# A change to a kernel

A Trainium2 kernel in raw Bass. Each change is traced through the code before it is run; then its result is given, and at the end why.

## The inputs

From the reference program:

~~~python
D_MODEL = 1024
BATCH = 1
SEQ = 256
DEPTH = 4
CHUNK = 64
N_MIXERS = 3
EPS = 1e-6
N_FOX = (DEPTH + 2) // 3
N_S5 = (DEPTH + 1) // 3
N_POOL = DEPTH // 3
FOX_HEADS = 16
FOX_HEAD_DIM = D_MODEL // FOX_HEADS
Q_BLOCK = 128
FOX_IN = 3 * D_MODEL + FOX_HEADS
FORGET_BIAS_CENTER = 3.0
S5_GROUP = 16
S5_GROUPS = D_MODEL // S5_GROUP
S5_STATE = 64
S5_DT_MIN = 1e-3
S5_DT_MAX = 1e-1
POOL_WINDOWS = (2, 4, 8, 16)
POOL_GROUPS = len(POOL_WINDOWS)
POOL_WIDTH = D_MODEL // POOL_GROUPS
D_FF = -(-8 * D_MODEL // (3 * 256)) * 256
F32 = jnp.float32
DEPTH_2 = 2
ROPE_BASE = 10000.0
LN_EPS = 1e-5
NEG = -1e30
RET_HEADS = 4
RET_DIM = 64
RET_W = RET_HEADS * RET_DIM
MLA_HEADS = 8
MLA_NOPE = 64
MLA_ROPE = 32
MLA_V = 64
MLA_Q_RANK = 256
MLA_KV_RANK = 128
MLA_W = MLA_HEADS * MLA_V
MLSTM_HEADS = 4
MLSTM_DIM = 64
MLSTM_W = MLSTM_HEADS * MLSTM_DIM
MLSTM_CONV = 4
MIX_W = RET_W + MLA_W + MLSTM_W
D_IN = sum(IN_SIZES)
D_FF_2 = 2816
N_EXPERTS = 8
TOP_K = 2
D_FF_EXPERT = 3584
def setup_inputs(seed=0):
    out = dict(first_inputs(seed))
    for name, value in second_inputs(seed + 1).items():
        if name != "x":
            out[name + "_2"] = value
    return out
def setup_inputs(seed=0):
    import zlib
    import numpy as np
    out = dict(_drawn_inputs(seed))
    spreads = {}
    factors = {'s5_a_re': 62.792,
     'pool_b': 7.781,
     'ret_gn_w_2': 28.514,
     'mla_q_norm_w_2': 8.0,
     'mla_kv_norm_w_2': 8.0,
     'mlstm_conv_b_2': 8.0,
     'mlstm_b_i_2': 8.0,
     'mlstm_gn_w_2': 8.0,
     'ln1_w_2': 3.332,
     'ln1_b_2': 3.355,
     'ln2_w_2': 3.801,
     'ln2_b_2': 3.406}
    for name, (base, spread) in spreads.items():
        noise = np.random.default_rng([zlib.crc32(name.encode()), seed]).standard_normal(out[name].shape)
        drawn = base * np.exp(spread * noise) if base else spread * noise
        out[name] = jnp.asarray(drawn.astype(out[name].dtype))
    for name, factor in factors.items():
        out[name] = (out[name] * factor).astype(out[name].dtype)
    return out
~~~

## The kernel

This version passes the check below. Parts that the changes do not touch are left out, as marked.

~~~python
from contextlib import ExitStack
import numpy as np
import concourse.bass as bass
from concourse import mybir
P = 128
S = 256
TT = S // P
D = 1024
KD = D // P
DEPTH1 = 4
N_HEADS = 16
HD = 64
D_FF = 2816
# ... lines 14 to 25 left out
NEG = -1e30
RING = 3
PROB_X = 23552
SLOT = 6144
FC = 256
NSUB = FC // P
CAP = 88
EW = 896
ET = EW // P
ET_A = 4
# ... lines 36 to 41 stand in the diff
ALU = mybir.AluOpType
ACT = mybir.ActivationFunctionType
F32 = mybir.dt.float32
BF16 = mybir.dt.bfloat16
# ... lines 46 to 49 left out
def constant_table():
# ... lines 51 to 56 left out
    chunk = np.where(q < (k // 64 + 1) * 64, 0.0, NEG)
    late["mla_mask"] = np.concatenate([chunk, np.zeros((P, P)), chunk], 1)
    up = np.where(q >= k, 0.0, NEG)
# ... lines 60 to 107 left out
    at, out, n = {}, [], 0
    for part in (early, late):
# ... lines 110 to 132 left out
        self.count = {}
# ... lines 134 to 140 left out
    def up(self, name, n=1):
        self.count[name] = self.count.get(name, 0) + n
        return self.value(name)
# ... lines 144 to 146 left out
        reg, adds, before, rounds = self.loops.pop()
# ... lines 148 to 159 left out
def build(nc, inp, table, out):
# ... lines 161 to 163 left out
    with ctx:
        def sb(name, shape, dt=F32):
            return ctx.enter_context(nc.sbuf_tensor(name, shape, dt))
        def sem(name):
            return ctx.enter_context(nc.semaphore(name))
        ring = sb("ring", [P, RING, SLOT])
# ... lines 170 to 177 left out
        arena = sb("arena", [P, ARENA])
# ... lines 179 to 184 left out
        ps = ctx.enter_context(nc.psum_tensor("ps", [P, 8, 512], F32))
# ... lines 186 to 217 left out
        v_rows = cv(TT, D)
# ... lines 219 to 221 left out
        cv = Carve()
        cv(TT, D)
        silu = cv(2, NSUB * S)
        hid = cv(2, NSUB * S)
# ... lines 226 to 237 stand in the diff
        v_g = cv(8, GPT, CK, C5)
        k_all = cv(8, CK, C5)
        uT = cv(8, S)
        b_zip = cv(C5 + G5 * 2 * C5)
        cv.at = 25616
        s5p = cv(12, G5)
        a_re, a_im, dt5, mag, phi_hi, phi_lo, k_re, k_im, t0, t1, t2, t3 = (s5p[:, i, :] for i in range(12))
# ... lines 245 to 273 left out
        rowv = arena[:, 15360:17408].rearrange("p (a n) -> p a n", a=2)
# ... lines 275 to 321 left out
        loaded = [sem(f"slot_loaded{i}") for i in range(RING)]
        released = [sem(f"slot_released{i}") for i in range(RING)]
# ... lines 324 to 328 left out
        x_part = sem("x_quarters_ready")
        z_ready = sem("normalised_rows_ready")
        norm_loaded = sem("norm_vectors_loaded")
        gate_scaled = sem("gate_scaled")
        t_ready = sem("weight_sums_ready")
# ... lines 334 to 340 stand in the diff
        full_dve = sem("psum_full_for_dve")
        drained_act = sem("act_drained_psum")
        drained_dve = sem("dve_drained_psum")
        act_to_dve = sem("act_result_for_dve")
        dve_to_act = sem("dve_result_for_act")
        dve_to_pe = sem("dve_result_for_pe")
        act_step = sem("act_step_done")
        dve_step = sem("dve_step_done")
        gate_full = sem("gate_full")
        up_full = sem("up_full")
        silu_ready = sem("silu_ready")
        hid_ready = sem("hidden_ready")
# ... lines 353 to 369 left out
        rows_loaded = sem("row_vectors_loaded")
# ... lines 371 to 379 left out
        PI = 3.1415925
        TWO_PI_HI, TWO_PI_LO = 6.28125, 2 * np.pi - 6.28125
        block = ctx.enter_context(nc.Block())
# ... lines 383 to 390 stand in the diff
            use = [0]
            sp.dma_start(x[:, :, :], inp["x"][0].rearrange("(t p) d -> p t d", p=P)).then_inc(x_loaded, 16)
            sp.dma_start(const[:, :], table[:, 0:n_early]).then_inc(const_loaded, 16)
            def slot_free():
                slot = use[0] % RING
                use[0] += 1
                if use[0] > RING:
                    sp.wait_ge(released[slot], t.up(f"released{slot}"))
                return slot
            def piece(w, c0, n, kt=KD):
                slot = slot_free()
                dst = ring[:, slot, 0:kt * n].rearrange("p (k n) -> p k n", n=n)
                src = w.rearrange("(k p) n -> p k n", p=P)[:, :, c0:c0 + n]
                cuts = [0, (kt + 2) // 3, (2 * kt + 2) // 3, kt] if kt > 2 else None
                if cuts:
                    for a, b in zip(cuts, cuts[1:]):
                        sp.dma_start(dst[:, a:b], src[:, a:b]).then_inc(loaded[slot], 16)
                else:
                    third = n // 4
                    for a, b in ((0, third), (third, 2 * third), (2 * third, n)):
                        sp.dma_start(dst[:, :, a:b], src[:, :, a:b]).then_inc(loaded[slot], 16)
            def chunk(gate, up, down, f0):
                slot = slot_free()
                for i, w in enumerate((gate, up)):
                    sp.dma_start(ring[:, slot, i * 2048:(i + 1) * 2048].rearrange("p (k n) -> p k n", n=FC),
                                 w.rearrange("(k p) n -> p k n", p=P)[:, :, bass.ds(f0, FC)]).then_inc(loaded[slot], 16)
                sp.dma_start(ring[:, slot, 4096:6144].rearrange("p (s n) -> p s n", n=D),
                             down[bass.ds(f0, FC), :].rearrange("(s p) n -> p s n", p=P)).then_inc(loaded[slot], 16)
            def ffn(key):
# ... lines 420 to 425 stand in the diff
                piece(w, 2048, 512)
                for c0 in (0, D, 512, D + 512):
                    piece(w, c0, 512)
                for c0 in (0, 512):
                    piece(inp["fox_w_out"][j], c0, 512)
            def s5():
                piece(inp["s5_w_in"][0], 0, 512)
                piece(inp["s5_w_in"][0], 512, 512)
                sp.wait_ge(taps_done, 1)
                for c0 in (0, D, 512, D + 512):
                    piece(inp["s5_w_glu"][0], c0, 512)
            def pool():
                piece(inp["pool_w"][0].rearrange("g c d -> (g c) d"), 0, S)
# ... lines 439 to 449 stand in the diff
                    piece(w, c0, n)
                piece(inp["mla_w_uq_2"][l], 0, 768, kt=2)
                piece(inp["mla_w_ukv_2"][l], 0, D, kt=1)
# ... lines 453 to 459 stand in the diff
                    for slot in PIECE_SLOTS[j]:
                        sp.wait_ge(released[slot], t.count[f"released{slot}"] + 1)
                else:
                    sp.wait_ge(z_ready, 4 * TT)
            def expert_stretch(gate, up, down, f0, first):
                def place(j):
                    if first:
                        place_free(j)
                    else:
                        sp.wait_ge(ex_released[j], t.up(f"ex_released{j}"))
                for j, (w, kh) in enumerate(((gate, 0), (up, 0), (gate, 1), (up, 1))):
# ... lines 471 to 479 left out
                sp.dma_start(pieces[5][:, 0:2 * D].rearrange("p (s n) -> p s n", n=D),
                             down[bass.ds(f0 + ET_A * P, 2 * P), :].rearrange("(p s) n -> p s n", s=2)).then_inc(ex_loaded[5], 16)
                sp.dma_start(pieces[5][:, 2 * D:3 * D], down[bass.ds(f0 + (ET - 1) * P, P), :]).then_inc(ex_loaded[5], 16)
            def moe_pass(b):
                for e in range(N_EXP):
                    gate, up, down = (inp[k][0, e] for k in ("moe_w_gate_2", "moe_w_up_2", "moe_w_down_2"))
                    done = 0
                    if b == e == 0:
                        expert_stretch(gate, up, down, 0, True)
                        done = 1
# ... lines 490 to 494 left out
            sp.wait_ge(overflow_ready, 1)
# ... lines 496 to 499 left out
            sp.wait_ge(out_ready, 1)
            sp.dma_start(out[0, 0:P, :], x[:, 0, :]).then_inc(out_stored, 16)
            sp.wait_ge(out_stored, 32)
        @block.scalar
        def _(act):
# ... lines 505 to 525 left out
            def then(ins):
                ins.then_inc(act_step, 1)
                act.wait_ge(act_step, t.up("act_step"))
# ... lines 529 to 548 left out
            def ffn(beside=None, fast=True):
                for c in range(N_CH):
                    par = t.count.get("gate_full", 0) % 2
                    t.up("gate_full")
                    act.wait_ge(gate_scaled, t.up("gate_scaled"))
                    g = gu[:, par, 0, :] if fast else silu[:, par, :]
                    act.activation(g, g, ACT.Silu).then_inc(silu_ready, 1)
                    if beside:
                        beside(c)
# ... lines 558 to 688 left out
            def turned_z(base, w, b, l):
                for j in (0, 2):
# ... lines 691 to 695 left out
                    last = drain(ins)
                return last
            def hybrid(l):
# ... lines 699 to 766 left out
                for c in range(4):
                    name, dst = ("ret_gn_w_2", c) if c < 2 else ("mlstm_gn_w_2", 4 + c)
# ... lines 769 to 866 left out
        def _(pe):
            t = Tally()
            use = [0]
            holder = {}
            def take():
                slot = use[0] % RING
                use[0] += 1
                pe.wait_ge(loaded[slot], t.up(f"loaded{slot}", 48))
                return slot
            def claim(*banks):
                for b in banks:
                    if b in holder:
                        pe.wait_ge(*holder.pop(b))
            def to_act(ins, *banks):
                ins.then_inc(full_act, 1)
                tk = (drained_act, t.up("drained_act"))
# ... lines 883 to 885 left out
            def to_dve(ins, *banks):
                ins.then_inc(full_dve, 1)
                tk = (drained_dve, t.up("drained_dve"))
                for b in banks:
                    holder[b] = tk
                return tk
            done_with = []
            def release(slot):
                done_with.append(slot)
            def carry(ins):
                if done_with:
                    ins.then_inc(released[done_with.pop()], 1)
                return ins
            def to_x(ins, part, bank):
                ins.then_inc(full_dve, 1)
                holder[bank] = (x_part, 4 * t.count["ver"] - 7 + part)
# ... lines 902 to 912 left out
            def rows(o, lhs, i, w, c0, n, kt=KD, k0=0, waits=()):
                for k in range(kt):
                    for first, tk in waits:
                        if k == first:
                            pe.wait_ge(*tk)
# ... lines 918 to 938 left out
            def xT_ready(tks):
                for tk in tks[2:]:
                    pe.wait_ge(*tk)
# ... lines 942 to 954 left out
            def scale_cols(b):
                pe.wait_ge(dve_to_pe, t.up("dve_to_pe"))
                claim(b)
                return to_dve(pe.matmul(ps[:, b, 0:S], lhsT=cst("ones"), rhs=r_diag[:, :, :].rearrange("p i n -> p (i n)"),
                                        start=True, stop=True), b)
            def turn_z(base):
                tks = []
                for i in range(TT):
                    pe.wait_ge(z_ready, t.up("z_ready"))
                    for j in range(4):
                        claim(base + j)
                        for kk in range(2):
                            k = 2 * j + kk
                            ins = pe.transpose(ps[:, base + j, (kk * TT + i) * P:(kk * TT + i + 1) * P],
                                               x[:, i, k * P:(k + 1) * P], ident)
                            if k == i == 0:
                                carry(ins)
# ... lines 972 to 978 stand in the diff
                h_par = h_of(t.count["hid_ready"] % 2)
                w = ring[:, slot, 4096:6144].rearrange("p (s n) -> p s n", n=D)
                def one(s, i, h):
                    return pe.matmul(ps[:, 4 + 2 * i + h, :], lhsT=h_par[:, s * S + i * P:s * S + (i + 1) * P],
                                     rhs=w[:, s, h * 512:(h + 1) * 512], start=(c == s == 0),
                                     stop=(c == N_CH - 1 and s == NSUB - 1), skip_group_check=True)
                if c < N_CH - 1:
                    for s in range(NSUB):
                        for i in range(TT):
                            for h in range(2):
                                ins = one(s, i, h)
                    ins.then_inc(released[slot], 1)
                    return
                t.up("ver")
                for h in range(2):
# ... lines 994 to 1003 stand in the diff
                slots = []
                for c in range(N_CH + 1):
                    if c < N_CH:
                        if c >= 4:
                            pe.wait_ge(turned_kept, c - 3)
                        par = (t.up("chunk") - 1) % 2
                        slot = take()
                        slots.append(slot)
                        claim(2 * par, 2 * par + 1)
                        for half, full in ((0, gate_full), (1, up_full)):
                            w = ring[:, slot, half * 2048:(half + 1) * 2048].rearrange("p (k n) -> p k n", n=FC)
                            for s in range(NSUB):
                                ins = feats(ps[:, 2 * par + half, s * S:(s + 1) * S], w, s * P, P, xT,
                                            waits=waits if c == half == s == 0 else ())
                            ins.then_inc(full, 1)
                        if c == 0:
                            scale_cols(4)
                    if c >= 1:
                        pe.wait_ge(hid_ready, t.count["hid_ready"] + 1)
# ... lines 1023 to 1081 stand in the diff
                    slot, w = wslot(512)
                    for i in range(TT):
                        b = 2 * c + i
                        claim(b)
                        to_x(rows(ps[:, b, :], mixT, i, w, 0, 512, waits=waits if b == 0 else ()), b, b)
                    release(slot)
            def fox(j):
# ... lines 1089 to 1091 left out
                to_dve(feats(ps[0:16, 7, 0:S], w, 512, 16, xT, waits=[(0, waits[1]), (4, waits[3])]), 7)
# ... lines 1093 to 1124 left out
                pe.wait_ge(dve_to_pe, t.up("dve_to_pe"))
# ... lines 1126 to 1195 left out
            def s5():
                waits = raw_xT((0, 1, 2, 3))
                for c in range(2):
                    slot, w = wslot(512)
                    for m in range(4):
# ... lines 1201 to 1207 left out
                        if m % 2 == 1:
                            tk = to_dve(ins, b)
# ... lines 1210 to 1213 left out
                for j in range(GPT):
# ... lines 1215 to 1222 left out
                    if j % 2:
                        tk = (to_act, to_dve)[j // 2 % 2](ins, j // 2)
# ... lines 1225 to 1293 left out
            def pool():
# ... lines 1295 to 1298 left out
                for j in range(4):
                    claim(j)
                    mix = cst(f"pool{WINDOWS[j]}")
                    for kk in range(2):
                        k = 2 * j + kk
                        o = ps[:, j, kk * S:(kk + 1) * S]
                        ins = pe.matmul(o, lhsT=xn[:, 0, k * P:(k + 1) * P], rhs=mix[:, 0:S], start=True, stop=False,
                                        skip_group_check=True)
# ... lines 1307 to 1325 left out
            def attend(pairs, scores, v_of, ahead=None, behind=None, bank=lambda h: 6 + h % 2, of_pair=None):
                pt = {}
                for i in range(pairs + 3):
# ... lines 1329 to 1344 left out
                    if i >= 3:
# ... lines 1346 to 1356 left out
                        old_tk, tk = (tk if h else None), to_dve(ins, b)
# ... lines 1358 to 1378 left out
            def hybrid(l, waits):
# ... lines 1380 to 1385 left out
                tk = to_act(ins, 4, 5)
# ... lines 1387 to 1532 left out
                slots = [wslot(512) for _ in range(2)]
# ... lines 1534 to 1564 left out
            def moe_pass(nth):
# ... lines 1566 to 1590 left out
                def sweep(j, kh, b0, frees, full):
# ... lines 1592 to 1594 left out
                    for f in range(ET):
                        w_f = w_pairs[:, :, f // 2, f % 2] if f < ET - 1 else w[:, :, f * P:(f + 1) * P]
                        bank, c0 = b0 + f // ET_A, f % ET_A * CAP
# ... lines 1598 to 1605 left out
                def down(j, s0, n, frees):
                    pe.wait_ge(ex_loaded[j], t.up(f"ex_loaded{j}", EX_LOADS[j]))
                    pe.wait_ge(hid_ready, t.up("hid_ready"))
                    w = pieces[j].rearrange("p (s n) -> p s n", n=D)
                    for m in range(KD):
                        o = ps[:, 4 + m // 4, (m % 4) * CAP:(m % 4 + 1) * CAP]
                        for s in range(n):
                            for h in HALVES:
                                ins = pe.matmul(o[h], lhsT=w[:, s, m * P + h.start:m * P + h.stop],
                                                rhs=hid_e[:, (s0 + s) * CAP:(s0 + s + 1) * CAP], start=False, stop=False,
                                                skip_group_check=True)
                                if m == s == h.start == 0:
                                    ins.then_inc(ex_released[frees], 1)
                    return ins
# ... lines 1620 to 1633 left out
                with pe.Fori(0, N_EXP) as e:
# ... lines 1635 to 1640 left out
                    for b in (4, 5):
                        pe.matmul(ps[:, b, :], lhsT=zeros[0:1, 0:P], rhs=zeros[0:1, :], start=True, stop=False,
                                  skip_group_check=True)
# ... lines 1644 to 1688 left out
            pe.matmul(pos, lhsT=cst("before"), rhs=sel.rearrange("p i e -> p (i e)"), start=True, stop=False,
                      skip_group_check=True)
# ... lines 1691 to 1699 left out
        def _(dve):
            t = Tally()
            def then(ins):
                ins.then_inc(dve_step, 1)
                dve.wait_ge(dve_step, t.up("dve_step"))
# ... lines 1705 to 1707 left out
            def signal(which, n=1):
                signal_op().then_inc(which, n)
            def drain(ins):
                ins.then_inc(drained_dve, 1)
                return t.up("drained_dve")
            def full():
                dve.wait_ge(full_dve, t.up("full_dve"))
            def raw_xT(g, banks, sums=True):
                for j, b in enumerate(banks):
# ... lines 1717 to 1721 left out
                    if sums and j == 1:
                        dve.wait_ge(drained_dve, t.value("drained_dve"))
                        token_sums(early=True)
                if sums:
                    dve.wait_ge(drained_dve, t.value("drained_dve"))
                    token_sums(early=False)
            def token_sums(early):
                (a11, a12), (a21, a22) = xA
                tt = dve.tensor_tensor
                if early:
                    tt(S3, a11, a21, ALU.subtract).then_inc(s_ready, 1)
                    t.up("s_ready")
                    return
                for o, a, b, op in ((S1, a21, a22, ALU.add), (S2, S1, a11, ALU.subtract), (S4, a12, S2, ALU.subtract)):
                    tt(o, a, b, op).then_inc(s_ready, 1)
                    dve.wait_ge(s_ready, t.up("s_ready"))
            def weight_sums(c, nth):
                use = FAST_USE[nth] + c
                slot, par = use % RING, (N_CH * (nth + 1) + c) % 2
                dve.wait_ge(loaded[slot], 48 * (use // RING + 1))
                (b11, b12), (b21, b22) = blocks(slot)
                t3, t2, t4 = (t_sum[:, par, i] for i in range(3))
                tt = dve.tensor_tensor
                then(tt(t3, b22, b12, ALU.subtract))
                then(tt(b12, b12, b11, ALU.subtract))
# ... lines 1747 to 1752 stand in the diff
                for i in range(TT):
                    ins = dve.tensor_scalar(r_diag[:, i, :], ident, small[:, 6 + i:7 + i], None, ALU.mult)
                ins.then_inc(dve_to_pe, 1)
            def scale_cols(b):
                full()
                dve.wait_ge(drained_dve, drain(dve.tensor_copy(r_cols[:, :], ps[:, b, 0:S])))
# ... lines 1759 to 1769 left out
            def add_x(o, src, alpha):
                if alpha is None:
                    return dve.tensor_tensor(o, o, src, ALU.add)
                return dve.scalar_tensor_tensor(out=o, in0=o, scalar=alpha, in1=src, op0=ALU.mult, op1=ALU.add)
# ... lines 1774 to 1776 left out
            def add_down(alpha):
                for h in range(2):
                    for i in range(TT):
                        full()
                        ins = add_x(x[:, i, h * 512:(h + 1) * 512], ps[:, 4 + 2 * i + h, :], alpha)
                        if alpha is None:
                            ins.then_inc(x_part, 1)
                        else:
                            normalise(ins, i, h)
            def ffn_plain(beside):
                scale_cols(4)
                for c in range(N_CH):
                    par = t.count.get("up_full", 0) % 2
                    dve.wait_ge(gate_full, t.count.get("up_full", 0) + 1)
                    dve.tensor_tensor(two(silu[:, par, :]), two(ps[:, 2 * par, :]), r_two, ALU.mult).then_inc(gate_scaled, 1)
                    dve.wait_ge(up_full, t.up("up_full"))
                    then(dve.tensor_tensor(two(hid[:, par, :]), two(ps[:, 2 * par + 1, :]), r_two, ALU.mult))
                    dve.wait_ge(silu_ready, t.up("silu_ready"))
                    dve.tensor_tensor(hid[:, par, :], silu[:, par, :], hid[:, par, :], ALU.mult).then_inc(hid_ready, 1)
# ... lines 1796 to 1802 stand in the diff
                u2, u3, u4 = (u_sum[:, i] for i in range(3))
# ... lines 1804 to 1809 stand in the diff
                        weight_sums(1, nth)
                    dve.wait_ge(gate_full, t.count.get("up_full", 0) + 1)
                    then(dve.tensor_copy(u2, prod(bA, 0)))
                    tt(out(0, 0), u2, prod(bD, 0), ALU.add)
                    then(tt(u2, u2, prod(bA, 1), ALU.add))
                    dve.wait_ge(mid_full, t.up("mid_full"))
                    tt(u3, u2, prod(bB, 0), ALU.add)
                    then(tt(u4, u2, prod(bB, 1), ALU.add))
                    tt(out(1, 1), u3, prod(bB, 1), ALU.add)
                    dve.wait_ge(up_full, t.up("up_full"))
# ... lines 1820 to 1839 stand in the diff
                        full()
                        ins = add_x(x[:, i, c * 512:(c + 1) * 512], ps[:, banks[2 * c + i], :], alpha)
                        if alpha is None:
                            ins.then_inc(x_part, 1)
                        else:
                            normalise(ins, i, c)
            def fox(j):
# ... lines 1847 to 1852 left out
                dve.wait_ge(drained_dve, drain(ins))
# ... lines 1854 to 1869 left out
                dve.tensor_copy(negC[HD:HD + 16, :], negC[0:16, :]).then_inc(dve_to_pe, 1)
# ... lines 1871 to 2021 left out
            def s5():
# ... lines 2023 to 2096 left out
                for c in range(2):
                    for i in range(TT):
                        full()
                        dve.wait_ge(act_to_dve, t.up("act_to_dve"))
                        b = 4 * c + i
                        tt = dve.tensor_tensor
                        dve.wait_ge(drained_dve, drain(tt(glu[:, 2 * c + i, :], glu[:, 2 * c + i, :], ps[:, b, :], ALU.mult)))
                        xs = x[:, i, c * 512:(c + 1) * 512]
# ... lines 2105 to 2120 stand in the diff
                    dve.wait_ge(act_to_dve, t.up("act_to_dve"))
                    then(dve.reciprocal(small[:, 6 + i:7 + i], small[:, 4 + i:5 + i]))
                    dve.tensor_scalar(xn[:, i, :], x[:, i, :], small[:, 6 + i:7 + i], None, ALU.mult).then_inc(dve_to_pe, 1)
                for i in range(TT):
                    ins = dve.tensor_tensor(x[:, i, :], x[:, i, :], rowv[:, 0, :], ALU.add)
# ... lines 2126 to 2132 left out
                dve.wait_ge(drained_dve, t.value("drained_dve"))
                weight_sums(0, 1)
                mix_out(banks=(4, 5, 6, 7))
            dve.memset(zeros[:, :], 0.0).then_inc(hid_ready, 1)
# ... lines 2137 to 2143 left out
            dve.wait_ge(drained_dve, drain(dve.tensor_copy(vec[:, 0:VEC_TOTAL], ps[:, 7, 0:VEC_TOTAL])))
# ... lines 2145 to 2160 left out
            def normalise(ins, i, h):
                dve.wait_ge(drained_dve, drain(ins))
                then(dve.bn_stats(small[:, 36 + 12 * i + 6 * h:42 + 12 * i + 6 * h], x[:, i, h * 512:(h + 1) * 512]))
                if h:
                    dve.bn_aggr(small[:, 60 + 2 * i:62 + 2 * i], small[:, 36 + 12 * i:48 + 12 * i]).then_inc(dve_to_act, 1)
                    dve.wait_ge(act_to_dve, t.up("act_to_dve"))
                    then(dve.reciprocal(small[:, 6 + i:7 + i], small[:, 4 + i:5 + i]))
                    dve.tensor_scalar(x[:, i, :], x[:, i, :], small[:, 60 + 2 * i:61 + 2 * i], small[:, 6 + i:7 + i],
                                      ALU.subtract, ALU.mult).then_inc(z_ready, 1)
# ... lines 2170 to 2193 left out
                def then(ins):
                    ins.then_inc(late_step, 1)
                    dve.wait_ge(late_step, t.up("late_step"))
# ... lines 2197 to 2415 left out
            lg, mx, ixf, oh1, oh2, sel, gate, posm, wgt, dif = (route[:, i] for i in range(10))
# ... lines 2417 to 2455 left out
~~~

## The check

Each version is built for the chip and then run in the instruction-level simulator with its race detector on. The run must end, and the outputs must be finite and agree with the reference within bounds. A version can fail by a data race, a semaphore race, a deadlock, NaN or inf, wrong values, a read of memory that it has not written, or a refusal by the build. The simulator fills memory that was never written with NaN and refuses most reads of bytes that still belong to an earlier tile.

## Change 1, to the kernel above

~~~diff
--- before.py
+++ after.py
@@ -36,6 +36,11 @@
 ET_B = ET - ET_A
 NCK, CK = 32, 8
 ARENA = 26384
+N_CH = D_FF // FC
+DOWN_LOADS = [range(1)] + [range(a, a + 2) for a in range(1, N_CH, 2)]
+FFN_USE = N_CH + len(DOWN_LOADS)
+HID_SLOT = FFN_USE - 3
+POOL_USE = 8 + N_CH + 6 + FFN_USE
 LATE_AT = 17408
 HALVES = (slice(0, 64), slice(64, 128))
 PASSES = -(-S // CAP)
@@ -226,12 +231,22 @@
         gu = arena[:, cv.at - 4 * NSUB * S:cv.at].rearrange("p (a u n) -> p a u n", a=2, u=2)
         t_sum = cv(2, 3 * 2 * 4 * P).rearrange("p a (t u k n) -> p a t u k n", t=3, u=2, k=4)
         u_sum = cv(3, 2 * P).rearrange("p a (u n) -> p a u n", u=2)
+        t_flat = t_sum.rearrange("p a t u k n -> p a t (u k n)")
+        h_sum = arena[:, 11008:11008 + 3 * N_CH * P].rearrange("p (t c n) -> p t c n", t=3, n=P)
         s_sum = arena[:, 13312:15360].rearrange("p (a k n) -> p a k n", a=4, k=4)
         S1, S2, S3, S4 = (s_sum[:, i] for i in range(4))
         xA = [[xT[:, 4 * h:4 * h + 4, i * P:(i + 1) * P] for h in range(2)] for i in range(TT)]
         def blocks(slot):
             w = ring[:, slot, 0:4096].rearrange("p (u k n) -> p u k n", u=2, n=FC)
             return [[w[:, :, 4 * h:4 * h + 4, f * P:(f + 1) * P] for f in range(2)] for h in range(2)]
+        def kept(use0, c, n=1):
+            at = 4096 + c % 4 * NSUB * S
+            return ring[:, (use0 + HID_SLOT + c // 4) % RING, at:at + n * NSUB * S]
+        def down_blocks(slot, n):
+            w = ring[:, slot, 0:n * NSUB * D].rearrange("p (q s n) -> p q s n", q=n, s=NSUB)
+            return [[w[:, :, s, h * 512:(h + 1) * 512] for h in range(2)] for s in range(2)]
+        def down_sums_at(par, n):
+            return (t_flat[:, par, i, 0:512 * n].rearrange("p (q n) -> p q n", n=512) for i in range(3))
         cv = Carve()
         cv(2 * TT * D)
         wT = cv(8, GPT, P)
@@ -334,7 +349,13 @@
         s_ready = sem("token_sums_ready")
         mid_full = sem("middle_products_full")
         prods_read = sem("products_read")
-        FAST_USE = [25, 37, 56, 76]
+        FAST_USE = [8 + N_CH + 6]
+        for between in (1, 8, 9):
+            FAST_USE.append(FAST_USE[-1] + FFN_USE + between)
+        down_full = sem("down_products_full")
+        down_read = sem("down_products_read")
+        sums_used = sem("down_weight_sums_used")
+        h_ready = sem("hidden_sums_ready")
         def x_at(ver):
             return (x_part, 4 * (ver - 1)) if 2 <= ver <= 9 else (x_ready, 1 if ver == 1 else ver - 8)
         full_act = sem("psum_full_for_act")
@@ -383,8 +404,6 @@
         gu1 = inp["ffn_w_gate_up"]
         FFNS = {("a", i): (gu1[i, :, 0:D_FF], gu1[i, :, D_FF:2 * D_FF], inp["ffn_w_down"][i]) for i in range(DEPTH1)}
         FFNS["b"] = (inp["ffn_w_gate_2"][0], inp["ffn_w_up_2"][0], inp["ffn_w_down_2"][0])
-        N_CH = D_FF // FC
-        POOL_USE = 8 + N_CH + 6 + N_CH
         @block.sync
         def _(sp):
             t = Tally()
@@ -420,6 +439,21 @@
                 gate, up, down = FFNS[key]
                 for c in range(N_CH):
                     chunk(gate, up, down, c * FC)
+            def ffn_two(key):
+                gate, up, down = FFNS[key]
+                for c in range(N_CH):
+                    slot = slot_free()
+                    dst = ring[:, slot, 0:4096].rearrange("p (u k n) -> p u k n", u=2, n=FC)
+                    g, u = (w.rearrange("(k p) n -> p k n", p=P)[:, :, c * FC:(c + 1) * FC] for w in (gate, up))
+                    sp.dma_start(dst[:, 0], g).then_inc(loaded[slot], 16)
+                    for k in (0, 4):
+                        sp.dma_start(dst[:, 1, k:k + 4], u[:, k:k + 4]).then_inc(loaded[slot], 16)
+                for cs in DOWN_LOADS:
+                    slot, n = slot_free(), NSUB * len(cs)
+                    dst = ring[:, slot, 0:n * D].rearrange("p (s n) -> p s n", n=D)
+                    w = down[cs[0] * FC:(cs[0] + len(cs)) * FC, :].rearrange("(s p) n -> p s n", p=P)
+                    for a, b, lo, hi in ((0, n // 2, 0, D), (n // 2, n, 0, 512), (n // 2, n, 512, D)):
+                        sp.dma_start(dst[:, a:b, lo:hi], w[:, a:b, lo:hi]).then_inc(loaded[slot], 16)
             def fox(j):
                 w = inp["fox_w_in"][j]
                 piece(w, 2560, 528)
@@ -439,11 +473,11 @@
             fox(0)
             ffn(("a", 0))
             s5()
-            ffn(("a", 1))
+            ffn_two(("a", 1))
             pool()
-            ffn(("a", 2))
+            ffn_two(("a", 2))
             fox(1)
-            ffn(("a", 3))
+            ffn_two(("a", 3))
             def hybrid(l):
                 w = inp["w_in_2"][l]
                 for c0, n in ((0, 512), (512, 512), (1440, 512), (1952, 520), (1024, 416)):
@@ -453,7 +487,7 @@
                 for c0 in (0, 512):
                     piece(inp["w_out_2"][l], c0, 512)
             hybrid(0)
-            ffn("b")
+            ffn_two("b")
             hybrid(1)
             def place_free(j):
                 if j < N_PIECES - 1:
@@ -972,7 +1006,7 @@
                         if i == TT - 1:
                             tks.append((2 * j, (to_act if j % 2 == 0 else to_dve)(ins, base + j)))
                 return tks
-            def down(c, slot, h_of, plain=True):
+            def down(c, slot, h_of):
                 if c == 0:
                     claim(4, 5, 6, 7)
                 pe.wait_ge(hid_ready, t.up("hid_ready"))
@@ -994,10 +1028,7 @@
                     for i in range(TT):
                         for s in range(NSUB):
                             ins = one(s, i, h)
-                        if plain:
-                            to_x(ins, 2 * h + i, 4 + 2 * i + h)
-                        else:
-                            to_dve(ins, 4 + 2 * i + h)
+                        to_x(ins, 2 * h + i, 4 + 2 * i + h)
                 release(slot)
             def ffn_plain(tks, beside):
                 waits = [(0, tks[1]), (4, tks[3])]
@@ -1023,59 +1054,97 @@
                         beside(c)
                         down(c - 1, slots[c - 1], lambda par: hid[:, par, :])
             def ffn(w11, w12, w22, banks=(0, 2, 1, 3), plain=True):
-                bA, bB, bD, bC = banks
                 turn0 = t.count.get("s_ready", 0)
                 t.up("s_ready", 4)
-                slots = []
-                for c in range(N_CH + 1):
-                    if c < N_CH:
-                        par = (t.up("chunk") - 1) % 2
-                        n = t.up("fast") - 1
-                        slot = take()
-                        slots.append(slot)
-                        if c == 0:
-                            for tk in w11:
-                                pe.wait_ge(*tk)
-                        else:
-                            pe.wait_ge(prods_read, n)
-                        (b11, b12), (b21, b22) = blocks(slot)
-                        t3, t2, t4 = (t_sum[:, par, i] for i in range(3))
-                        (a11, a12), (a21, a22) = xA
-                        def product(bank, at, x_of, w_of):
-                            if c == 0 and at == 0:
-                                claim(bank)
-                            for u in range(2):
-                                o = ps[:, bank, at + u * P:at + (u + 1) * P]
-                                for k in range(4):
-                                    for h in HALVES:
-                                        ins = pe.matmul(o[h], lhsT=w_of[:, u, k, h], rhs=x_of[:, k, :], start=(k == 0),
-                                                        stop=(k == 3))
-                                        carry(ins)
-                            return ins
-                        product(bA, 0, a11, b11)
-                        for tk in w12 if c == 0 else ():
+                use0 = use[0]
+                fast0 = t.count.get("fast", 0)
+                sums0 = t.count.get("t_ready", 0)
+                hid0 = t.count["hid_ready"]
+                (a11, a12), (a21, a22) = xA
+                for c in range(N_CH):
+                    par = (t.up("chunk") - 1) % 2
+                    t.up("fast")
+                    slot = take()
+                    bA, bB, bD, bC = banks if c % 2 == 0 else (4, 5, 6, 7)
+                    if c == 0:
+                        for tk in w11:
                             pe.wait_ge(*tk)
-                        product(bD, 0, a12, b21)
-                        pe.wait_ge(t_ready, n + 1)
-                        if c == 0:
-                            pe.wait_ge(s_ready, turn0 + 1)
-                        product(bB, 0, S3, t3)
-                        for tk in w22 if c == 0 else ():
-                            pe.wait_ge(*tk)
-                        product(bC, 0, a22, t4)
-                        if c == 0:
-                            pe.wait_ge(s_ready, turn0 + 3)
-                        product(bA, 2 * P, S2, t2).then_inc(gate_full, 1)
-                        product(bB, 2 * P, S1, b12).then_inc(mid_full, 1)
-                        if c == 0:
-                            pe.wait_ge(s_ready, turn0 + 4)
-                        product(bC, 2 * P, S4, b22).then_inc(up_full, 1)
-                        if c == 0 and plain:
-                            scale_cols(4)
-                    if c >= 1:
-                        down(c - 1, slots[c - 1], lambda par: gu[:, par, 0, :], plain)
-                for b in banks:
-                    holder[b] = (prods_read, t.count["fast"])
+                    elif c >= 2:
+                        pe.wait_ge(prods_read, fast0 + c - 1)
+                    (b11, b12), (b21, b22) = blocks(slot)
+                    t3, t2, t4 = (t_sum[:, par, i] for i in range(3))
+                    def product(bank, at, x_of, w_of):
+                        if c < 2 and at == 0:
+                            claim(bank)
+                        for u in range(2):
+                            o = ps[:, bank, at + u * P:at + (u + 1) * P]
+                            for k in range(4):
+                                for h in HALVES:
+                                    ins = pe.matmul(o[h], lhsT=w_of[:, u, k, h], rhs=x_of[:, k, :], start=(k == 0),
+                                                    stop=(k == 3))
+                                    carry(ins)
+                        return ins
+                    product(bA, 0, a11, b11)
+                    for tk in w12 if c == 0 else ():
+                        pe.wait_ge(*tk)
+                    product(bD, 0, a12, b21)
+                    pe.wait_ge(t_ready, sums0 + c + 1)
+                    if c == 0:
+                        pe.wait_ge(s_ready, turn0 + 1)
+                    product(bB, 0, S3, t3)
+                    for tk in w22 if c == 0 else ():
+                        pe.wait_ge(*tk)
+                    product(bC, 0, a22, t4)
+                    if c == 0:
+                        pe.wait_ge(s_ready, turn0 + 3)
+                    product(bA, 2 * P, S2, t2).then_inc(gate_full, 1)
+                    product(bB, 2 * P, S1, b12).then_inc(mid_full, 1)
+                    if c == 0:
+                        pe.wait_ge(s_ready, turn0 + 4)
+                    product(bC, 2 * P, S4, b22).then_inc(up_full, 1)
+                    release(slot)
+                    if c == 0 and plain:
+                        scale_cols(7)
+                order = ((3, 5), (4, 4), (5, 6), (1, 0), (2, 1), (6, 2), (7, 3))
+                drained0 = t.count["drained_dve"]
+                last_order = ((1, 0), (2, 1), (6, 2), (7, 3), (4, 4), (3, 5), (5, 6))
+                for n, cs in enumerate(DOWN_LOADS):
+                    last = n == len(DOWN_LOADS) - 1
+                    slot = take()
+                    (b11, b12), (b21, b22) = down_blocks(slot, len(cs))
+                    t3, t2, t4 = down_sums_at((t.count["chunk"] + N_CH + n) % 2, len(cs))
+                    pe.wait_ge(hid_ready, hid0 + cs[-1] + 1)
+                    pe.wait_ge(h_ready, t.count.get("h_ready", 0) + cs[-1] // 4 + 1)
+                    pe.wait_ge(t_ready, sums0 + N_CH + n + 1)
+                    if n == 0:
+                        pe.wait_ge(prods_read, fast0 + N_CH - 1)
+                    for which, bank in last_order if last else order:
+                        if n == 0 and bank == 0:
+                            pe.wait_ge(prods_read, fast0 + N_CH)
+                        for q, c in enumerate(cs):
+                            h = kept(use0, c).rearrange("p (f i n) -> p f i n", f=2, i=2)
+                            lhs, rhs = {1: (h[:, 0, 0], b11), 2: (h[:, 1, 0], b21), 3: (h_sum[:, 2, c], b22),
+                                        4: (h[:, 1, 1], t4), 5: (h_sum[:, 0, c], b12), 6: (h_sum[:, 1, c], t2),
+                                        7: (h[:, 0, 1], t3)}[which]
+                            ins = carry(pe.matmul(ps[:, bank, :], lhsT=lhs, rhs=rhs[:, q, :], start=(n == 0),
+                                                  stop=(last and q == len(cs) - 1), skip_group_check=True))
+                        if last:
+                            ins.then_inc(down_full, 1)
+                            if which in (2, 4, 5):
+                                part = {2: 0, 4: 1, 5: 3}[which]
+                                holder[bank] = (x_part, 4 * t.count["ver"] - 3 + part) if plain else (drained_dve, drained0 + part + 1)
+                            else:
+                                holder[bank] = (down_read, t.up("down_read"))
+                    release(slot)
+                    if not last:
+                        ins.then_inc(sums_used, 1)
+                t.up("h_ready", 3)
+                t.up("t_ready", FFN_USE)
+                t.up("hid_ready", N_CH)
+                t.up("ver")
+                if not plain:
+                    t.up("drained_dve", 4)
+                holder[7] = (prods_read, t.count["fast"])
             def mix_out(waits):
                 t.up("ver")
                 for c in range(2):
@@ -1747,6 +1816,30 @@
                 then(tt(t2, b22, b12, ALU.subtract))
                 ins = tt(t4, b21, t2, ALU.subtract)
                 ins.then_inc(t_ready, 1)
+            def down_sums(n, nth):
+                use, cs = FAST_USE[nth] + N_CH + n, DOWN_LOADS[n]
+                slot = use % RING
+                dve.wait_ge(loaded[slot], 48 * (use // RING + 1))
+                if n >= 2:
+                    dve.wait_ge(sums_used, t.count.get("sums_used", 0) + n - 1)
+                (b11, b12), (b21, b22) = down_blocks(slot, len(cs))
+                t3, t2, t4 = down_sums_at((N_CH * (nth + 1) + 9 + n) % 2, len(cs))
+                tt = dve.tensor_tensor
+                then(tt(t3, b22, b12, ALU.subtract))
+                then(tt(b12, b12, b11, ALU.subtract))
+                then(tt(t2, b22, b12, ALU.subtract))
+                tt(t4, b21, t2, ALU.subtract).then_inc(t_ready, 1)
+            def hidden_sums(g, nth):
+                n = min(4, N_CH - 4 * g)
+                dve.wait_ge(hid_ready, 1 + N_CH * (nth + 1) + 4 * g + n)
+                h = kept(FAST_USE[nth], 4 * g, n).rearrange("p (c f i n) -> p c f i n", c=n, f=2, i=2)
+                h11, h12, h21, h22 = h[:, :, 0, 0], h[:, :, 1, 0], h[:, :, 0, 1], h[:, :, 1, 1]
+                s1, s2, s4 = (h_sum[:, i, 4 * g:4 * g + n] for i in range(3))
+                tt = dve.tensor_tensor
+                then(tt(s1, h21, h22, ALU.add))
+                tt(h21, h11, h21, ALU.subtract)
+                then(tt(s2, s1, h11, ALU.subtract))
+                tt(s4, h12, s2, ALU.subtract).then_inc(h_ready, 1)
             def scale_diag():
                 dve.wait_ge(act_to_dve, t.up("act_to_dve"))
                 then(dve.reciprocal(small[:, 6:8], small[:, 4:6]))
@@ -1796,7 +1889,6 @@
                     beside(c)
                 add_down(None)
             def ffn(nth, alpha=None, beside=None, banks=(0, 2, 1, 3)):
-                bA, bB, bD, bC = banks
                 tt = dve.tensor_tensor
                 def prod(bank, n):
                     return ps[:, bank, 2 * P * n:2 * P * (n + 1)].rearrange("p (u n) -> p u n", u=2)
@@ -1804,6 +1896,7 @@
                 for c in range(N_CH):
                     par = t.count.get("up_full", 0) % 2
                     g, u = gu[:, par, 0, :], gu[:, par, 1, :]
+                    bA, bB, bD, bC = banks if c % 2 == 0 else (4, 5, 6, 7)
                     def out(f, i):
                         return gu[:, par, :, f * S + i * P:f * S + (i + 1) * P]
                     if c == 0:
@@ -1820,20 +1913,61 @@
                     tt(out(1, 0), u4, prod(bC, 1), ALU.add)
                     tt(out(0, 1), u3, prod(bC, 0), ALU.add).then_inc(prods_read, 1)
                     dve.wait_ge(prods_read, t.up("prods_read"))
-                    if 0 < c < N_CH - 1:
-                        weight_sums(c + 1, nth)
+                    if c == 0 and alpha is None:
+                        scale_cols(7)
+                    if c + 2 < N_CH:
+                        weight_sums(c + 2, nth)
+                    else:
+                        down_sums(c + 2 - N_CH, nth)
                     if alpha is None:
-                        if c == 0:
-                            scale_cols(4)
                         tt(two(g), two(g), r_two, ALU.mult).then_inc(gate_scaled, 1)
                         then(tt(two(u), two(u), r_two, ALU.mult))
                     else:
                         signal(gate_scaled, 1)
                     dve.wait_ge(silu_ready, t.up("silu_ready"))
-                    tt(g, g, u, ALU.mult).then_inc(hid_ready, 1)
-                    if beside:
-                        beside(c)
-                add_down(alpha)
+                    tt(kept(FAST_USE[nth], c), g, u, ALU.mult).then_inc(hid_ready, 1)
+                    if c in (4, 8):
+                        hidden_sums(c // 4 - 1, nth)
+                hidden_sums(2, nth)
+                for n in range(2, len(DOWN_LOADS)):
+                    down_sums(n, nth)
+                t.up("sums_used", len(DOWN_LOADS) - 1)
+                if beside:
+                    beside()
+                add_products(alpha)
+            def add_products(alpha):
+                tt = dve.tensor_tensor
+                v2, v3 = (gu[:, 0, i, :] for i in range(2))
+                quarter = [[x[:, i, h * 512:(h + 1) * 512] for h in range(2)] for i in range(TT)]
+                def product_full():
+                    dve.wait_ge(down_full, t.up("down_full"))
+                def done(ins, i, h):
+                    if alpha is None:
+                        ins.then_inc(x_part, 1)
+                    else:
+                        normalise(ins, i, h)
+                def read(ins):
+                    ins.then_inc(down_read, 1)
+                    dve.wait_ge(down_read, t.up("down_read"))
+                product_full()
+                read(dve.tensor_copy(v2, ps[:, 0, :]))
+                then(add_x(quarter[0][0], v2, alpha))
+                product_full()
+                done(tt(quarter[0][0], quarter[0][0], ps[:, 1, :], ALU.add), 0, 0)
+                product_full()
+                read(tt(v2, v2, ps[:, 2, :], ALU.add))
+                then(add_x(quarter[0][1], v2, alpha))
+                product_full()
+                read(tt(v3, v2, ps[:, 3, :], ALU.add))
+                then(add_x(quarter[1][0], v3, alpha))
+                then(add_x(quarter[1][1], v3, alpha))
+                product_full()
+                done(tt(quarter[1][0], quarter[1][0], ps[:, 4, :], ALU.add), 1, 0)
+                product_full()
+                read(tt(quarter[0][1], quarter[0][1], ps[:, 5, :], ALU.add))
+                product_full()
+                done(tt(quarter[0][1], quarter[0][1], ps[:, 6, :], ALU.add), 0, 1)
+                done(tt(quarter[1][1], quarter[1][1], ps[:, 6, :], ALU.add), 1, 1)
             def mix_out(alpha=None, banks=(0, 1, 2, 3)):
                 for c in range(2):
                     for i in range(TT):
@@ -2105,16 +2239,15 @@
                         tt(xs, xs, glu[:, 2 * c + i, :], ALU.add).then_inc(x_part, 1)
                     if c == 0:
                         weight_sums(0, 0)
-            def pool_weights(c):
-                if c == N_CH - 1:
-                    dve.wait_ge(rows_loaded, t.up("rows_loaded", 32))
-                    slot, uses = POOL_USE % RING, POOL_USE // RING + 1
-                    dve.wait_ge(loaded[slot], 48 * uses)
-                    w = ring[:, slot, 0:2048].rearrange("p (g k n) -> p g k n", g=4, k=2)
-                    by_group = rowv[:, 1, :].rearrange("p (g n) -> p g n", g=4).unsqueeze(2).to_broadcast([P, 4, 2, S])
-                    then(dve.tensor_tensor(w, w, by_group, ALU.mult))
-                    then(dve.tensor_tensor(rowv[:, 0, :], rowv[:, 0, :], rowv[:, 1, :], ALU.mult))
-                    signal(dve_to_pe, 1)
+            def pool_weights():
+                dve.wait_ge(rows_loaded, t.up("rows_loaded", 32))
+                slot, uses = POOL_USE % RING, POOL_USE // RING + 1
+                dve.wait_ge(loaded[slot], 48 * uses)
+                w = ring[:, slot, 0:2048].rearrange("p (g k n) -> p g k n", g=4, k=2)
+                by_group = rowv[:, 1, :].rearrange("p (g n) -> p g n", g=4).unsqueeze(2).to_broadcast([P, 4, 2, S])
+                then(dve.tensor_tensor(w, w, by_group, ALU.mult))
+                then(dve.tensor_tensor(rowv[:, 0, :], rowv[:, 0, :], rowv[:, 1, :], ALU.mult))
+                signal(dve_to_pe, 1)
             def pool():
                 dve.wait_ge(late_loaded, 16)
                 for i in range(TT):
~~~

### Trace

1. The diff, hunk by hunk.
 - Constants: N_CH and POOL_USE move to the top, and DOWN_LOADS, FFN_USE and HID_SLOT are added there.
 - Arena views: `t_flat` re-views `t_sum`. `h_sum` is `arena[:, 11008:11008 + 3 * N_CH * P]`. `kept`, `down_blocks` and `down_sums_at` are views of `ring` and `t_sum`.
 - Semaphores: `down_full`, `down_read`, `sums_used` and `h_ready` are added, and FAST_USE is recomputed.
 - SP: `ffn_two` loads gate/up chunks, then six down loads. It replaces `ffn` for four FFNs.
 - PE: `down` loses `plain`. `ffn` now alternates banks 0-3 and 4-7, then runs seven down products.
 - DVE: `down_sums`, `hidden_sums` and `add_products` are added. Hidden rows go to `kept`, and `pool_weights` runs once.

2. Constants. N_CH = 2816/256 = 11. DOWN_LOADS is {0}, {1,2}, {3,4}, {5,6}, {7,8}, {9,10}, so there are 6 loads, FFN_USE = 17 and HID_SLOT = 14. FAST_USE = 25, 43, 68, 94. Counting SP uses: fox 8 (0-7), ffn a0 11 (8-18), s5 6 (19-24), ffn a1 25-41, pool 42, ffn a2 43-59, fox 60-67, ffn a3 68-84, hybrid 9 (85-93), ffn b 94-110. These match FAST_USE and POOL_USE = 42. The total after hybrid(1) is 120, and the old total was 96. Both are 0 mod 3, so slot numbering afterwards keeps its phase.

3. Can `kept` collide with weights in a slot? `kept` uses columns 4096 + c%4*512, up to 6144. Gate/up use 0:4096, and a pair of down chunks uses 4*1024 = 4096 columns. Chunks 0-3 sit in the slot of use0+14 (down load n=3), 4-7 in n=4's slot and 8-10 in n=5's. The n=3 release follows loads 0-2, which read chunks 0-4. The n=4 release follows chunks 7 and 8, and the n=5 release follows everything. A later wide piece (528*8 = 4224 columns) therefore waits for the last reader through `sp.wait_ge(released[slot], ...)`. The ring part closes.

4. First chunks on PE and DVE, nth = 0. Chunk 0 uses banks 0,2,1,3 and chunk 1 uses 4-7, each with `if c < 2 and at == 0: claim(bank)`. `scale_cols(7)` on PE leaves `holder[7]`, and chunk 1's bC = 7 claims it. Chunk c >= 2 waits `prods_read` for fast0 + c - 1, which is the drain of chunk c-2, the earlier user of those banks. DVE at c = 0 calls `weight_sums(2)` into the parity of chunk 0, after `up_full` of chunk 0. PE has finished t2, t3 and t4 of chunk 0 by then, because the skill states that MATMULs complete in program order. This closes too.

5. Where does `h_sum` lie? It holds 3*11*128 = 4224 columns, 11008 to 15232. The unchanged line is `s_sum = arena[:, 13312:15360]`, so 13312-15232 belongs to both. By part:
 - `h_sum[:, 0]` is 11008-12416.
 - `h_sum[:, 1]` is 12416-13824.
 - `h_sum[:, 2]` is 13824-15232.
 - S1 is 13312-13824, S2 is 13824-14336, S3 is 14336-14848 and S4 is 14848-15360.
 
 The question is whether the S sums are dead before `h_sum` is written.

6. When are S sums read? `product(bA, 2 * P, S2, t2)`, and the products with S1, S3 and S4, stand inside `for c in range(N_CH)`. They are read in all 11 chunks. `token_sums` is called from `raw_xT`, and no printed line recomputes it within `ffn`.

7. When is `h_sum` written? `if c in (4, 8): hidden_sums(c // 4 - 1, nth)`. At c = 4, g = 0 and n = 4. The last line, `tt(s4, h12, s2, ALU.subtract).then_inc(h_ready, 1)`, writes `h_sum[:, 2, 0:4]` = 13824 to 14336, exactly all of S2. At c = 8, s2 of chunk 7 lands at 13312 in S1, and s4 of chunks 4-7 covers S3.

8. Is that write ordered against PE? Before it DVE has waited for `up_full` of chunk 4, `silu_ready` of chunk 4, and `hid_ready` at 1 + 11 + 4 = 16, which its own earlier chunks satisfy. None of these implies that PE has finished chunk 5. In the other direction, PE chunk 5 needs `prods_read` = fast0 + 4 (chunk 3 drained) and `t_ready` for `weight_sums(5)`, issued by DVE at c = 3. Chunk 6 needs `prods_read` fast0 + 5 and `weight_sums(6)`, issued at c = 4 before the hidden sums. So the S2 reads of chunks 5 and 6 have no edge either way with the DVE write to S2. The engines are independent streams synchronised only by semaphores, as the Trainium skill's architecture page says. This is an SBUF read against an SBUF write with nothing between them.

9. Could ordering arise through ACT? Its `silu_ready` for chunk 4 follows DVE's `gate_scaled` for chunk 4, which follows chunk 4's products only. That gives no edge to chunk 5.

10. What follows the race? Chunk 7 waits for `weight_sums(7)`, issued by DVE at c = 5 after the write. Its S2 read is therefore at least issued after the hidden sums were begun, and it multiplies hidden data in place of token sums. Chunks 7 to 10 would give finite but wrong values, even if chunks 5 and 6 happened to read in time.

11. Remaining places, briefly. `down_sums` parities alternate with chunk parity: n = 0 has 11(nth+1)+9, the parity of chunk 9, and DVE calls it at c = 9 after chunk 9's products. n >= 2 waits on `sums_used`. In the down phase, banks 4-6 wait `prods_read` fast0+10 and chunk 9's banks 4-7 come from the odd chunk, while bank 0 waits fast0+11. Bank order 5,4,6,0 at n = 0 places that wait before banks 0-3 are written. In `add_products`, `down_full` arrives in `last_order`, banks 0 to 6, and DVE reads them in that order. Operands are SBUF with at most one PSUM input, which is legal. No deadlock shows here, and these places come later than chunk 5 in any case.

12. Weighing. The one fault found is `h_sum` laid over S1-S4 while these are live. It is met first at ffn a1, chunk 4 on DVE against chunks 5 and 6 on PE, with no semaphore edge, so it is unordered on every schedule. The wrong values of chunks 7-10 come later. A race detector should report the S2 overlap before any output is compared. Forecast: a data race.

Verdict before the run: it fails with a data race (chance of passing: 4 in 100).

### Result

The version failed with a data race.

~~~text
RaceCondition: Single-core race (core 0)
WRITE(arena) without proper synchronization with prior op READ(arena) which is PE instruction #2161, but this WRITE is only synchronized with PE instructions through #2087.
Prior Instruction I-5827 :  PE Matmult out=[dt.float32@ps_set+264576:[[4096, 64], [1, 128]]] in=[dt.float32@arena_set+13824:[[26384, 128], [1, 128]], dt.float32@arena_set+5696:[[26384, 128], [1, 64]]] start_tensor_calc=True stop_tensor_calc=False tile_size=(128, 64) tile_position=(0, 64) 
Current Instruction I-14765 : DVE TensorTensor wait:S[dve_step_done]>=183 out=[dt.float32@arena_set+13824:[[26384, 128], [1, 512]]] in=[dt.float32@ring_set+4352:[[18432, 128], [512, 4], [1, 128]], dt.float32@arena_set+12416:[[26384, 128], [1, 512]]] op=AluOpType.subtract  update:S[hidden_sums_ready]++1
~~~

## Trying a fix

Step 8 found it: READ arena+13824 is chunk 5's `S2`, the WRITE is `s4` of `hidden_sums(0)`, called at c = 4. All groups should wait for chunk 10's `up_full`. Separately, PE's down parity, 22 + 11 + n, opposes DVE's 11 + 9 + n; `N_CH` must go.

~~~diff
--- before.py
+++ after.py
@@ -1113,5 +1113,5 @@
                     slot = take()
                     (b11, b12), (b21, b22) = down_blocks(slot, len(cs))
-                    t3, t2, t4 = down_sums_at((t.count["chunk"] + N_CH + n) % 2, len(cs))
+                    t3, t2, t4 = down_sums_at((t.count["chunk"] + n) % 2, len(cs))
                     pe.wait_ge(hid_ready, hid0 + cs[-1] + 1)
                     pe.wait_ge(h_ready, t.count.get("h_ready", 0) + cs[-1] // 4 + 1)
@@ -1927,7 +1927,6 @@
                     dve.wait_ge(silu_ready, t.up("silu_ready"))
                     tt(kept(FAST_USE[nth], c), g, u, ALU.mult).then_inc(hid_ready, 1)
-                    if c in (4, 8):
-                        hidden_sums(c // 4 - 1, nth)
-                hidden_sums(2, nth)
+                for g in range(3):
+                    hidden_sums(g, nth)
                 for n in range(2, len(DOWN_LOADS)):
                     down_sums(n, nth)
~~~

Chunk 10's `up_full` follows the last read of S1 to S4, so the overlay becomes safe without new space. `h_ready` still rises three times. Load 0 needs only `down_sums(0)` and these sums, and its first matmul frees the slot for load 2, so no cycle appears. With equal parities PE reads the sums DVE wrote. The remaining risk is a left-out user of columns 11008 to 13312, or a left-out count. Chance of passing: 77 in 100.

The patched version passed the check.

The pass confirms that the reported race is gone, with finite and matching outputs; the patched version was not run on a chip. Waiting for chunk 10 cures it, and the matching parity was not tested alone. It gives up the overlap of hidden groups 0 and 1 with later chunks' products. The forecast's "Load 0 needs only `down_sums(0)` and these sums" is false: it also waits for `hid_ready` and `prods_read`, which DVE raises earlier.

## Why change 1 failed

The Trainium skill's architecture overview gives the first rule: engines synchronise only through semaphores, and unsynchronised access to the same memory is a real hazard. Before the change, no printed line wrote the columns of S1 to S4 within the fast chunk loop, so within that loop their readers needed no order after `s_ready`.

The second rule comes from the code: a semaphore count says that a half of `t_sum` was written, and both engines must also name the same half. DVE's expression continues the chunk numbering, while the PE line added `N_CH` to a counter that already held the current chunks. `t_ready` therefore announced one half and PE would have read the other.

A chip is harmed by the first fault, since chunks 7 to 10 read overwritten token sums on any schedule. The second would also multiply hidden rows and hidden sums by the wrong weight sums.

The trace in hindsight. Steps 5 to 8 decided the first fault, and the message bears them out.

Step 11 is incomplete: it checked the parity of `down_sums` on DVE only. The PE line `(t.count["chunk"] + N_CH + n) % 2` runs after the loop has already counted the 11 chunks. At nth = 0 and n = 0 it gives (22 + 11) % 2 = 1, while DVE writes parity 20 % 2 = 0. PE would have read the half that `down_sums(1)` fills, without a wait for it. This fault comes later than the race, and no run showed it; the patched version drops `N_CH`, which gives parity 0 on both engines.

The pass also supports step 3's ring argument and the bank and `prods_read` arguments of steps 4 and 11, in the simulator.

To carry over. When a new scratch view is placed over an arena by raw columns, intersect its range with each older view. Where they overlap, check that every engine's last use of the old data is ordered before the first write that replaces it. When two engines compute a buffer parity separately, evaluate both expressions with the counters as they stand at that line.
